# A change to a kernel

A Trainium2 kernel in raw Bass. Each change is traced through the code before it is run; then its result is given, and at the end why.

## The inputs

From the reference program:

~~~python
D_MODEL = 1024
BATCH = 1
SEQ = 256
DEPTH = 1
N_HEADS_A = 8
N_KV_HEADS_A = 2
HEAD_DIM_A = 64
IDX_HEADS = 8
IDX_DIM = 64
TOPK_MAX = 256
Q_BLOCK = 128
CONV_CH = 512
CONV_WIDTH = 31
N_MEM = 256
MEM_HEADS = 4
MEM_HEAD_DIM = 128
N_BRANCHES = 3
N_GROUPS = 4
EXPERTS_PER_GROUP = 8
N_EXPERTS = N_GROUPS * EXPERTS_PER_GROUP
TOP_K_INNER = 2
D_FF_EXPERT = 256
ROPE_THETA = 10000.0
EPS = 1e-6
SPLIT_SIZES = (
    N_HEADS_A * HEAD_DIM_A,
    N_KV_HEADS_A * HEAD_DIM_A,
    N_KV_HEADS_A * HEAD_DIM_A,
    IDX_HEADS * IDX_DIM,
    IDX_DIM,
    IDX_HEADS,
    2 * CONV_CH,
    MEM_HEADS * MEM_HEAD_DIM,
    N_BRANCHES * D_MODEL,
)
IN_COLS = sum(SPLIT_SIZES)
DEPTH_2 = 2
HEAD_DIM = 64
MIX_WIDTH = D_MODEL
ATT_Q_HEADS = (MIX_WIDTH // 2) // HEAD_DIM
ATT_KV_HEADS = 2
ATT_GROUP = ATT_Q_HEADS // ATT_KV_HEADS
ATT_WIDTH = ATT_Q_HEADS * HEAD_DIM
ATT_KV_WIDTH = ATT_KV_HEADS * HEAD_DIM
WINDOW = 128
BLOCK = 128
RWKV_HEADS = (MIX_WIDTH // 4) // HEAD_DIM
N_MOD = 9
def setup_inputs(seed=0):
    out = dict(first_inputs(seed))
    for name, value in second_inputs(seed + 1).items():
        if name != "x":
            out[name + "_2"] = value
    return out
def setup_inputs(seed=0):
    import zlib
    import numpy as np
    out = dict(_drawn_inputs(seed))
    spreads = {}
    factors = {'b_gate': 8.0,
     'ln_b': 4.933,
     'g_mem': 3.443,
     'g_qm': 8.0,
     'g_km': 3.572,
     'b_re': 8.0,
     'att_q_gain_2': 7.604,
     'att_k_gain_2': 7.569,
     'att_sinks_2': 12.271,
     'rwkv_w_w2_2': 8.0,
     'rwkv_a0_2': 3.63,
     'rwkv_a_w2_2': 4.054,
     'rwkv_k_k_2': 2.67,
     'rwkv_gn_w_2': 3.482,
     'rwkv_gn_b_2': 21.868}
    for name, (base, spread) in spreads.items():
        noise = np.random.default_rng([zlib.crc32(name.encode()), seed]).standard_normal(out[name].shape)
        drawn = base * np.exp(spread * noise) if base else spread * noise
        out[name] = __import__('jax').numpy.asarray(drawn.astype(out[name].dtype))
    for name, factor in factors.items():
        out[name] = (out[name] * factor).astype(out[name].dtype)
    return out
~~~

## The kernel

This version passes the check below. Parts that the changes do not touch are left out, as marked.

~~~python
import math
from contextlib import ExitStack
from dataclasses import dataclass
import numpy as np
import concourse.bass as bass
from concourse import mybir
P = 128
D = 1024
KD = D // P
T = 256
NT = T // P
EPS = 1e-6
# ... lines 13 to 24 left out
CHUNK = 64
# ... lines 26 to 32 left out
def _constants():
# ... lines 34 to 53 left out
    row, tok = p[:, None] % CHUNK, np.arange(CHUNK)[None, :]
    strict, incl = (row < tok).astype(np.float32), (row <= tok).astype(np.float32)
    eyes = (row == tok).astype(np.float32)
    levels = []
    for m in (1, 2, 4, 8, 16, 32):
        blk = row // (2 * m) == tok // (2 * m)
        levels.append((blk & (row % (2 * m) < m) & (tok % (2 * m) >= m)).astype(np.float32))
    reset = np.tile((np.arange(T) % CHUNK != 0).astype(np.float32), (P, 1))
# ... lines 62 to 65 left out
    parts = dict(ones=ones, small=small, eye=eye, half=half, rot=rot, dup0=dup0, dup1=dup1, cos=cos,
                 sin=sin, causal0=causal0, causal1=causal1, window1=window1, strict=strict, incl=incl, eyes=eyes,
                 reset=reset, before=(p[:, None] < p[None, :]).astype(np.float32),
                 iota=np.tile(p.astype(np.float32), (P, 1)), **{f"level{n}": v for n, v in enumerate(levels)})
    at, where = 0, {}
# ... lines 71 to 84 left out
SEMAPHORES = {
    "const_in": "constants", **{f"x_in{n}": "two chunks of the tokens' features" for n in range(KD // 2)},
    "mem_in": "the memory's features", "first_in": "the first norms' gains",
    "zeros": "zeros for products that nobody reads",
    "vectors_in": "the other small inputs", "const_more": "the other constants",
    **{f"slab{s}_in": "a weight slab in this slot" for s in range(SLOTS)},
    **{f"ada_in{r}": "a piece of w_ada in this place" for r in range(4)}, "out_written": "the result is in DRAM",
    "d_in0": "the down weights of an even unit", "d_in1": "those of an odd one",
    "for_act": "a product for ScalarE", "for_dve": "a product for VectorE", "for_gather": "a chunk of gathered h",
    "read_by_act": "ScalarE has read one and written what came of it",
    "read_by_dve": "VectorE has read one and written what came of it",
    "up_done": "gate|up of a step", "half_mid": "a unit's first four chunks of up weights are used",
    "tr_done": "a step's activations, turned", "down_done": "a unit's part of the output",
    "bank_done": "one of the first three banks of a part's output is complete",
    "scattered": "a group's output is added to its tokens", "c_in": "c in every partition",
    "y_done": "the recurrence's output is complete",
    "act_step": "a step of its own chain", "c_act": "silu(c) in every partition",
    "mem_sq": "squares of the memory", "mem_sum": "their sum over the chunks",
    "sq": "two chunks of squares, or one of the last two of a norm", "sq_pair": "the sum of two chunks of squares", "rs": "reciprocal norms", "ki_sq": "squares of the index key",
    "qka_sq": "squares of attention queries and key", "qkm_sq": "squares of memory queries and keys",
    "rl_ready": "rectified index logits", "glu_in": "conv value and gate", "att_exp": "exponentials and sums",
    "att_pT": "transposed probabilities", "oa_ready": "sparse attention output", "om_ready": "memory attention output",
    "swa_ready": "window attention output", "ob_ready": "conv branch output", "ob_gate": "its sigmoid", "memh_used": "memory keys and values are projected", "router_exp": "the router's exponentials",
    "silu_ready": "silu of a gate block", "praw_ready": "RWKV projections", "lora_in": "low-rank inputs",
    "sw_ready": "decay and rate sigmoids", "kk_sq": "squares of the removal key", "att_sq": "squares of q and k",
    "w_ready": "decay products", "sconv_in": "short conv inputs", "m1_ready": "first half of a doubling",
    "r_ready": "a chunk's right-hand side", "yc_sq": "squares of the centred output",
    "kdup_ready": "keys on both partition halves",
    "uhi_ready": "the high part of half of a unit's up weights", "dhi_ready": "that of its down weights",
    "gt_hi": "a step's turned activations, high part (or whole, for a gathered tile)",
    "hg_high": "the high part of a chunk of the gathered h", "y_copied": "half of a group's output, on chip",
    "tok_ready": "h by tokens",
    "h_high": "the high part of a chunk of the normalised residual",
    "in_high": "the high part of the first norm's output, then of a chunk of the gated sum",
    "ulo_ready": "the low part of half of a unit's up weights", "dlo_ready": "that of its down weights",
    "gt_lo": "a step's turned activations, low part", "hg_low": "a chunk of the gathered h, low part",
    "h_split": "both parts of a chunk of the normalised residual",
    "in_split": "both parts of the first norm's output, then of a chunk of the gated sum",
    "dve_step": "a step of its own chains", "hn": "a chunk of the normalised residual",
    "memh": "a chunk of the normalised memory", "memh_all": "all of it, its source is free",
    "rs_used": "the reciprocal norms are used", "ki_normed": "index key, normed", "idx_roped": "index queries and key",
    "qka_normed": "queries and key, normed", "rl_used": "rectified logits are used", "qa_roped": "queries, rotated",
    "ka_roped": "key, rotated", "dsa_mask": "the mask of selected keys", "qkm_normed": "memory queries and keys, normed",
    "conv_y": "convolution output", "att_max": "scaled scores and their maxima", "att_p": "probabilities",
    "yc_ready": "centred output", "yn_ready": "scaled output", "merged": "gated sum of the branches",
    "x_ready": "a chunk of the residual", "router_max": "the groups' maximum",
    "router_top2": "the two best experts' logits", "goh_ready": "each token's group, one-hot",
    "ids_ready": "the groups in the order of work", "perm_ready": "the gathering matrices",
    "cin_ready": "combine weights within a token's group", "cg_ready": "those of the gathered tokens",
    "phi_ready": "the high part of a slab of a split projection", "plo_ready": "and its low part",
    "gut": "a step's hidden activations", "ada_step": "128 sums of adaLN, a column",
    "state_ready": "the recurrent state",
    "pm_ready": "token-shifted projections", "kk_raw": "removal key before its norm", "cs_ready": "summed log decays",
    "kk_sum": "its clamped squared norm", "bonus_in": "r k r_k", "rwkv_in": "the recurrence's operands",
    "att_normed": "q and k, normed", "ab_ready": "the first coupling's operands",
    "att_rs": "reciprocal norms of q or k", "off_ready": "off-diagonal blocks", "solve_ready": "the inverses",
    "tt_ready": "the inverses of pairs", "u_ready": "a chunk's solution", "y_ready": "the output on chip", "y_mean": "its sums", "mix_ready": "RWKV output",
    "conv_ready": "short convolution's output",
}
SHORT_FIRST, OUT_EARLY = 2, 4
FFN_UNITS = 11
GATHER_PLACES = 3
GATES_PLAIN = 2
VALUES = P + 8
FIRST = P + 8
SCORES_AT = {2: (0, 1), 3: (2, 3), 4: (4, 5), 5: (6, 7)}
GATE_SLABS, OUT_SLABS, MIX_SLABS = (24 - GATES_PLAIN) // 2, 4, 6
STAGE1_SLABS = GATE_SLABS + OUT_SLABS
@dataclass
class Unit:
    kind: str
    group: int
    x: int
    seg: int
    u: int
    steps: list
    halves: list
def plan():
    kinds = [[("full", 0, x) for x in range(PER_GROUP)]
# ... lines 164 to 166 left out
    for seg, members in enumerate(kinds):
        here, s0 = [], s
        for n, (kind, group, x) in enumerate(members):
# ... lines 170 to 197 left out
COUPLED = {1: ("BT", "kap", "al", "strict"), 2: ("C1T", "be", "rho", "incl"), 3: ("C2T", "kap", "rho", "incl")}
class Seen:
    def __init__(self):
        self.n, self.i, self.per, self.at = {}, None, {}, {}
# ... lines 202 to 207 left out
        self.i, self.per, self.at = i, per, dict(self.n)
# ... lines 209 to 215 left out
def build(nc, a, out, dbg=None):
    F = mybir.dt.float32
# ... lines 218 to 223 left out
    with ctx:
        def sb(name, shape):
            return ctx.enter_context(nc.sbuf_tensor(name, shape, F))
        S = {name: ctx.enter_context(nc.semaphore(name)) for name in SEMAPHORES}
# ... lines 228 to 231 left out
        at, part = 0, {}
        for name, n in VECTORS:
            part[name] = vectors[:, at:at + n]
            at += n
        par0, par1, par2, taps, b_ada, bbc = (part[n] for n in ("par0", "par1", "par2", "taps", "b_ada", "bbc"))
        router = part["router"].rearrange("p (k c) -> p k c", k=KD)
        lora_wa, lora_g = (part[n].rearrange("p (l t) -> p l t", l=LAYERS) for n in ("lora_wa", "lora_g"))
# ... lines 239 to 256 left out
        bank = [ctx.enter_context(nc.psum_tensor(f"bank{i}", [P, 512], F)) for i in range(8)]
# ... lines 258 to 305 left out
        permT = [rsB[:, 0:T], rsB[:, T:2 * T], part["router"][:, 0:T]]
# ... lines 307 to 317 left out
        B2 = layout(0, q=(4, T), k=(T,), kdup=(2, T), v=(NT, P), praw=(8, 1 + T),
                    pm=(8, T), W=(2, T), gB=(2, T), sw=(2, T), csp=(2, T), Winv=(2, T), Wprev=(2, T), aa=(2, T),
                    kk=(2, T), al=(2, T), be=(2, T), kap=(2, T), rho=(2, T), bon=(2, T),
                    ysh=(8, T), AT=(2, 512), BT=(2, 512), Tm=(2, 512), TT=(2, 512), off=(2, 512),
                    M1=(2, 512), R=(T,), state=(2, P), cb=(2, T), cc=(2, T), ch=(2, T), cu=(2, 2 + T),
# ... lines 323 to 325 left out
        for n, name in enumerate(("vt", "bt", "kt", "negU")):
# ... lines 327 to 330 left out
        CB = 4 * CHUNK
        HALVES = (slice(0, CHUNK), slice(CHUNK, P))
# ... lines 333 to 336 left out
        def blocks(v):
            return v.rearrange("p (a b) -> p a b", b=CHUNK)
        decays = B2["sw"].offset - region[:, 0:1].offset
        for n, name in enumerate(("sc", "pr")):
# ... lines 341 to 398 left out
        def place(s):
            return bank[s % (2 if unit_of(s).seg == 0 else 4)]
# ... lines 401 to 408 left out
        GROUPS = [(t, h) for t in range(NT) for h in (0, 1, 4, 5)]
# ... lines 410 to 416 left out
        def _(pe):
            w = Seen()
            n_slab = [0]
            def mm(o, lhsT, rhs, start=False):
                return nc.tensor.matmul(o, lhsT, rhs, start=start, stop=True, skip_group_check=True)
            def product(consumer):
# ... lines 423 to 431 left out
                return bank[b]
# ... lines 433 to 437 left out
            def ring_free(b):
                who, k = next((r for n, r in reversed(list(enumerate(ring))) if n % RING == b), (None, 0))
# ... lines 440 to 478 left out
            def projection_split(w_hi, x_hi, x_lo):
                here = {}
                def block(b):
# ... lines 482 to 484 left out
                    cols = slice((b % 2) * P, (b % 2 + 1) * P)
# ... lines 486 to 494 left out
            def project_split(blocks, w_hi, x_hi, x_lo, paced=None, high=None, consumer="act"):
                for b in blocks:
                    if b % 2 == 0:
                        hi, lo = split_slab(b // 2, w_hi)
                    if paced and b == 0:
                        places = [product(consumer)[:, 0:T] for _ in range(2)]
                        for kc in range(KD):
                            pe.wait_ge(S[high], w(high))
                            for x, ps in enumerate(places):
                                cols = slice(x * P, (x + 1) * P)
# ... lines 505 to 507 left out
                            for x, ps in enumerate(places):
# ... lines 509 to 514 left out
                    cols = slice((b % 2) * P, (b % 2 + 1) * P)
# ... lines 516 to 548 left out
            def attention(groups, q, kdup, v, pr, pT, mem=False, sink=False):
# ... lines 550 to 571 left out
                def output(g):
# ... lines 573 to 588 left out
            def attend(groups, *args, **kw):
                scores, turn, output = attention(groups, *args, **kw)
# ... lines 591 to 893 left out
            own = attention(GROUPS, B1["qa"], B1["kdup"], B1["va"], B1["pr"], B1["pT"])
            mem = attention(MEM_GROUPS, B1["qm"], B1["km"], B1["vm"], B1["pr"], B1["pT"], mem=True)
            both = [(own, g) for g in range(len(GROUPS))] + [(mem, g) for g in range(len(MEM_GROUPS))]
            for i in range(len(both) + 2):
# ... lines 898 to 911 left out
                if i >= 2:
                    (_, _, output), g = both[i - 2]
                    output(g)
# ... lines 915 to 938 left out
            for n, (mat, t, c) in enumerate((("ones", 0, 0), ("ones", 1, 0), ("before", 0, 1), ("ones", 0, 2),
# ... lines 940 to 950 left out
            for group in ((0, 1), (2,)):
                ps = product("act")
                for n, i in enumerate(group):
# ... lines 954 to 969 left out
            for l in range(LAYERS):
                for part in range(2):
                    norm_sum_paired()
                    keep_warm(6)
                    if part == 0:
# ... lines 975 to 980 left out
                    short = projection(hT, 4, "act")
                    short(0)
# ... lines 983 to 1005 left out
                    for b in range(1, SHORT_FIRST):
                        short(b)
                    pe.wait_ge(S["ab_ready"], w("ab_ready"))
                    def coupling(left, right):
                        places = [product("dve") for _ in range(2)]
                        for x in range(4):
                            t, c = x // 2, x % 2
                            for rows in HALVES:
                                tok = slice(t * P + rows.start, t * P + rows.stop)
                                for g, heads in enumerate(HALVES):
                                    m = mm(places[g][rows, x * CHUNK:(x + 1) * CHUNK], V[left][heads, c, tok],
                                           V[right][heads, c, tok], x == 0)
                                    if x == 3 and rows.start:
                                        m.then_inc(S["for_dve"], 1)
                    def chunk_products(ps, left, right, at=0, first=True):
                        for x in range(4):
                            for rows in HALVES:
                                X = slice(x * CHUNK, (x + 1) * CHUNK)
                                m = mm(ps[rows, at + x * CHUNK:at + (x + 1) * CHUNK], left[rows, X],
                                       right[rows, X] if right is not None else C("eyes")[rows, :],
# ... lines 1026 to 1037 left out
                    scores, turn, output = attention(GROUPS, V["q"], V["kdup"], V["v"], V["pr"], V["pT"],
                                                      sink=True)
                    short(SHORT_FIRST)
# ... lines 1041 to 1043 left out
                    for lev in range(1, 6):
# ... lines 1045 to 1050 left out
                        if lev == 1:
# ... lines 1052 to 1054 left out
                            short(SHORT_FIRST + 1)
# ... lines 1056 to 1068 left out
                        if lev > 1:
                            output(lev - 2)
# ... lines 1071 to 1075 left out
                        for j in range(KD):
                            m = mm(ps[:, 0:P], last[0][:, j, (b % 2) * P:(b % 2 + 1) * P], hT[:, j, t * P:(t + 1) * P],
                                   j == 0)
                        m.then_inc(S["for_act"], 1)
                        if b % 2 and t:
                            used("for_act")
                    for c4 in range(T // CHUNK):
                        t, rows = c4 // 2, HALVES[c4 % 2]
                        tok = slice(c4 * CHUNK, (c4 + 1) * CHUNK)
                        X = [slice((2 * t + h // 2) * CHUNK, (2 * t + h // 2 + 1) * CHUNK) for h in range(4)]
                        if c4 == 0:
                            pe.wait_ge(S["solve_ready"], w("solve_ready"))
                        ps = product("act")
                        for h in range(4):
                            mm(ps[rows, h * 64:(h + 1) * 64], chunks("BT", h % 2)[rows, X[h]],
                               V["vt"][rows, t, h * 64:(h + 1) * 64], h == 0)
                        pe.wait_ge(S["state_ready"], w("state_ready"))
                        for c in range(2):
# ... lines 1094 to 1101 stand in the diff
                        for h in range(4):
                            m = mm(ps[rows, h * 64:(h + 1) * 64], inverse("TT", h % 2)[rows, X[h]],
                                   V["R"][rows, h * 64:(h + 1) * 64], h == 0)
                        m.then_inc(S["for_dve"], 1)
                        def outputs(left, right):
                            for h in range(4):
                                o = bank[7][HALVES[h % 2], (h // 2) * T + c4 * CHUNK:(h // 2) * T + (c4 + 1) * CHUNK]
                                m = mm(o, V[left][rows, t, h * 64:(h + 1) * 64], chunks(right, h % 2)[rows, X[h]])
                            return m
                        outputs("vt", "C2T")
# ... lines 1112 to 1122 stand in the diff
                        if c4 == 3:
                            m.then_inc(S["y_done"], 1)
                        if 5 + c4 < len(GROUPS):
                            scores(5 + c4)
                        output(4 + c4)
                    pe.wait_ge(S["swa_ready"], w("swa_ready"))
                    pe.wait_ge(S["conv_ready"], w("conv_ready"))
                    parts = [V["o"][:, j, :] for j in range(4)] + [V["yr"][:, j, :] for j in range(2)] \
                        + [V["cy"][:, j, :] for j in range(2)]
                    slabs, places = [], []
                    def out_early(b):
                        if b % 2 == 0:
                            slabs.append(arrive().rearrange("p (k c) -> p k c", k=KD))
                        places.append(product("dve"))
                        for j in (0, 1, 2, 3, 6, 7):
                            mm(places[b][:, 0:T], slabs[b // 2][:, j, (b % 2) * P:(b % 2 + 1) * P], parts[j], j == 0)
                    out_early(0)
                    pe.wait_ge(S["y_ready"], w("y_ready"))
                    mm(bank[7][:, :], C("half"), V["W"], True).then_inc(S["y_mean"], 1)
                    out_early(1)
                    pe.wait_ge(S["yc_sq"], w("yc_sq"))
                    pair_sum(sq[:, 0:2, :])
# ... lines 1145 to 1162 left out
        def _(act):
# ... lines 1164 to 1172 left out
            def take():
                act.wait_ge(S["for_act"], w("for_act"))
                return bank[next(banks)]
            def read(ins):
                ins.then_inc(S["read_by_act"], 1)
                w("read_by_act")
# ... lines 1179 to 1181 left out
            def evac(dst, src_cols=None, func=ACT.Copy, shape=None, **kw):
# ... lines 1183 to 1186 left out
                read(nc.scalar.activation(dst, src, func, **kw))
            def rsqrt_of(ps_ap, dst, scale, bias, sem=None):
# ... lines 1189 to 1193 left out
                read(ins)
# ... lines 1195 to 1197 left out
                started.add("rs")
# ... lines 1199 to 1217 left out
            def attention(groups, sc, pr, pT, o, mem=False, sink=None):
# ... lines 1219 to 1229 left out
                def turned(g):
                    n = 2 * width[groups[g][0]]
                    ps = take()
                    read(nc.scalar.activation(pT[:, g % 2, 0:n], ps[:, 0:n], ACT.Copy))
                    act.wait_ge(S["read_by_act"], w.n["read_by_act"])
                    act.sem_inc(S["att_pT"], 1)
                def output(g):
# ... lines 1237 to 1245 left out
                    read(nc.scalar.activation(dst, src.rearrange("p (a b) -> p a b", a=2), ACT.Copy))
                return exps, turned, output
            def attend(groups, sc, pr, pT, o, sem, **kw):
                exps, turned, output = attention(groups, sc, pr, pT, o, **kw)
                for g in range(len(groups) + 1):
                    if g < len(groups):
                        exps(g)
                    if g:
                        turned(g - 1)
                        output(g - 1)
# ... lines 1256 to 1290 left out
            def moe():
# ... lines 1292 to 1302 left out
                def copy_y(i):
# ... lines 1304 to 1306 left out
                    nc.scalar.activation(y_few[:, 0:512], bank[2][:, :], ACT.Copy).then_inc(S["y_copied"], 1)
                for kc in range(KD):
# ... lines 1309 to 1311 left out
                    nc.scalar.activation(hg_hi[:, kc, :], bank[2 + 2 * (kc % GATHER_PLACES)][:, 0:GS], ACT.Copy)\
# ... lines 1313 to 1368 left out
            for n, x in enumerate(range(0, KD, 2)):
# ... lines 1370 to 1390 left out
            read(nc.scalar.activation(B1["wi"], both[:, :, P:VALUES], ACT.Copy, scale=8 ** -0.5))
            def index_scores(g):
# ... lines 1393 to 1397 left out
                read(nc.scalar.activation(B1["rl"][:, g % 2, :, 0:wd],
# ... lines 1399 to 1465 left out
            own = attention(GROUPS, B1["sc"], B1["pr"], B1["pT"], B1["oa"])
            mem = attention(MEM_GROUPS, B1["sc"], B1["pr"], B1["pT"], B1["om"], mem=True)
            both = [(own, g) for g in range(len(GROUPS))] + [(mem, g) for g in range(len(MEM_GROUPS))]
            for i in range(len(both) + 2):
# ... lines 1470 to 1475 left out
                if i >= 2:
                    (_, _, output), g = both[i - 2]
                    output(g)
# ... lines 1479 to 1512 left out
            for l in range(LAYERS):
# ... lines 1514 to 1532 left out
                short = [V[dst][:, c, :] for dst in ("cb", "cc", "ch") for c in range(2)]
# ... lines 1534 to 1577 left out
                exps, turned, output = attention(GROUPS, V["sc"], V["pr"], V["pT"], V["o"], sink=l)
# ... lines 1579 to 1595 left out
                for c4 in range(4):
                    rows = HALVES[c4 % 2]
# ... lines 1598 to 1621 left out
        def _(dve):
# ... lines 1623 to 1628 left out
            def read(ins):
                ins.then_inc(S["read_by_dve"], 1)
                dve.wait_ge(S["read_by_dve"], w("read_by_dve"))
            def step(ins):
                ins.then_inc(S["dve_step"], 1)
                w("dve_step")
            def later(k=0):
                dve.wait_ge(S["dve_step"], w.n["dve_step"] - k)
# ... lines 1637 to 1639 left out
            def norm(src, gain, dst, sem="hn", bias=None, split=False, hi=h_hi, lo=h_lo):
                dve.wait_ge(S["rs"], w("rs"))
                for j in range(KD + 3):
                    if j < KD:
                        ins = V_.scalar_tensor_tensor(dst[:, j, :], src[:, j, :], gain(j), rsB[:, 0:T],
# ... lines 1645 to 1752 left out
            def ada_piece(seg, p):
                l, c0, _, rate = ADA_PLAN[seg]
                o, r = 72 * l + c0 + p, p % (2 * rate)
                part = (ffn_ada if seg else moe_ada)[r]
# ... lines 1757 to 1759 left out
            def add_output(seg, gate, name, k):
                for x in range(4):
# ... lines 1762 to 1770 left out
                    for d in (2 * x, 2 * x + 1):
                        V_.scalar_tensor_tensor(xT[:, d, :], bank[4 + x][:, (d % 2) * T:(d % 2 + 1) * T], gate(d),
                                                xT[:, d, :], ALU.mult, ALU.add).then_inc(S["x_ready"], 1)
                dve.wait_ge(S["x_ready"], w("x_ready", KD))
            def moe():
# ... lines 1776 to 1793 left out
                def copy_y(i):
# ... lines 1795 to 1797 left out
                    V_.tensor_copy(y_few[:, 512:1024], bank[3][:, :]).then_inc(S["y_copied"], 1)
# ... lines 1799 to 1869 left out
            def modulation(l, parts):
# ... lines 1871 to 1875 left out
                for s in parts:
                    tile, ga, _ = par_at(("g_ffn1_2", "g_mix_2", "g_ffn2_2")[s], l)
                    link(V_.scalar_tensor_tensor(modg[:, l * 6 + s, :],
                                                 ada[:, at + (3 * s + 1) * 8:at + (3 * s + 2) * 8],
                                                 1.0, tile[:, ga:ga + 8], ALU.add, ALU.mult))
                    f = 1.0 if s == 1 else 0.5
                    link(V_.tensor_scalar(modg[:, l * 6 + 3 + s, :],
                                          ada[:, at + (3 * s + 2) * 8:at + (3 * s + 3) * 8],
                                          1.0, f, ALU.add, ALU.mult))
# ... lines 1885 to 1889 left out
            for n in (4, 2, 1):
                link(V_.tensor_tensor(sq[:, 0:n, :], sq[:, 0:n, :], sq[:, n:2 * n, :], ALU.add))
# ... lines 1892 to 1902 left out
            def index_score(g):
# ... lines 1904 to 1906 left out
                for j in range(2):
# ... lines 1908 to 1911 left out
                    else:
                        link(V_.scalar_tensor_tensor(dst, src, wcol, dst, ALU.mult, ALU.add))
                dve.sem_inc(S["rl_used"], 1)
            def best_keys(t):
                wd = P * (t + 1)
                pick = B1["pick"][:, t, 0:wd]
                link(V_.tensor_tensor(pick, B1["score"][:, t, 0:wd], C(f"causal{t}"), ALU.add))
# ... lines 1919 to 1922 left out
                link(V_.scalar_tensor_tensor(B1["amask"][:, t, 0:wd], pick, -NEG, C(f"causal{t}"),
                                             ALU.mult, ALU.add))
# ... lines 1925 to 1932 left out
            for k in range(TAPS):
                if k in SCALES_AT:
                    later()
# ... lines 1936 to 1941 left out
                if k in ROPES_AT:
                    later()
# ... lines 1944 to 1950 left out
                for c in range(4):
                    src, tap = B1["u"][:, c, k:k + T], taps[:, k * 4 + c:k * 4 + c + 1]
                    if k == 0:
                        step(V_.tensor_scalar(B1["y"][:, c, :], src, tap, col("conv_b", c), ALU.mult, ALU.add))
                    else:
                        later(3)
                        step(V_.scalar_tensor_tensor(B1["y"][:, c, :], src, tap, B1["y"][:, c, :],
                                                     ALU.mult, ALU.add))
            later()
# ... lines 1960 to 1971 left out
            for c in range(4):
                ins = V_.scalar_tensor_tensor(B1["y"][:, c, :], ps[:, 0:T], -1.0 / 512, B1["y"][:, c, :],
                                              ALU.mult, ALU.add)
                if c < 3:
                    step(ins)
            later()
            read(ins)
# ... lines 1979 to 1985 left out
            later()
# ... lines 1987 to 1989 left out
            for c in range(4):
                m = V_.scalar_tensor_tensor(B1["ob"][:, c, :], B1["y"][:, c, :], col("ln_b", c), B1["ob"][:, c, :],
                                            ALU.add, ALU.mult)
# ... lines 1993 to 1995 left out
            def merge(br, d):
                ps = take()
                g = B1["gate"][:, br * KD + d, :]
                if br == 1:
                    read(V_.tensor_tensor(B1["merged"][:, d, :], g, ps[:, 0:T], ALU.mult))
                else:
                    read(V_.tensor_tensor(B1["tmp"][:, 0:T], g, ps[:, 0:T], ALU.mult))
                    link(V_.tensor_tensor(B1["merged"][:, d, :], B1["merged"][:, d, :], B1["tmp"][:, 0:T],
                                          ALU.add))
            own = attention(GROUPS, B1["sc"], B1["pr"], 64 ** -0.5, lambda t: B1["amask"][:, t, 0:P * (t + 1)])
            mem = attention(MEM_GROUPS, B1["sc"], B1["pr"], P ** -0.5, None, mem=True)
            both = [(own, g) for g in range(len(GROUPS))] + [(mem, g) for g in range(len(MEM_GROUPS))]
# ... lines 2008 to 2028 left out
            def residual(gate, ahead=None):
                for d in range(KD):
# ... lines 2031 to 2033 left out
                    if gate is None:
                        read(V_.tensor_tensor(xT[:, d, :], xT[:, d, :], ps[:, 0:T], ALU.add))
                    else:
                        read(V_.scalar_tensor_tensor(xT[:, d, :], ps[:, 0:T], gate(d), xT[:, d, :],
                                                     ALU.mult, ALU.add))
# ... lines 2039 to 2043 left out
            later()
# ... lines 2045 to 2051 left out
            read(V_.tensor_tensor(route2("lg", 36), ps[:, 0:128].rearrange("p (a b) -> p a b", a=2)[:, :, 0:36],
                                  b3(bbc[:, 0:36], NT), ALU.add))
# ... lines 2054 to 2056 left out
            later()
# ... lines 2058 to 2062 left out
            later()
# ... lines 2064 to 2074 left out
            link(V_.tensor_reduce(g0, g0m, AX, ALU.add))
            link(V_.tensor_scalar(id_up, iota4, g0, None, ALU.add))
            link(V_.tensor_scalar(id_wrap, id_up, 4.0, -4.0, ALU.is_ge, ALU.mult))
            link(V_.tensor_tensor(ids[0:1, 0:4], id_up[0:1, :], id_wrap[0:1, :], ALU.add))
            dve.sem_inc(S["ids_ready"], 1)
            read(V_.tensor_tensor(route2("place4", 4), ps[:, 4:12].rearrange("p (a b) -> p a b", a=2), route2("goh", 4),
                                  ALU.mult))
            router_low(1, KD)
            step(V_.tensor_reduce(route2("place", 1), route2("place4", 4), AX, ALU.add))
            link(V_.tensor_reduce(route2("gid", 1), route2("gid4", 4), AX, ALU.add))
            link(V_.tensor_scalar(route2("far", 1), route2("gid", 1), g0, None, ALU.subtract))
            link(V_.tensor_scalar(route2("wrap", 1), route2("far", 1), 0.0, 4.0, ALU.is_lt, ALU.mult))
            link(V_.tensor_tensor(route2("far", 1), route2("far", 1), route2("wrap", 1), ALU.add))
# ... lines 2088 to 2092 left out
            later()
            dve.sem_inc(S["perm_ready"], 1)
            for t in range(NT):
                step(V_.tensor_reduce(route("ein", t, 8), elog[:, t, :].rearrange("p (g e) -> p e g", g=N_GROUP),
                                      AX, ALU.add))
            later()
            for t in range(NT):
                step(V_.max(route("e8", t, 8), route("ein", t, 8)))
            later()
# ... lines 2102 to 2107 left out
            later()
# ... lines 2109 to 2111 left out
            link(V_.scalar_tensor_tensor(route2("d", 1), route2("e21", 1), 1.0, route2("gsum", 1), ALU.add, ALU.mult))
# ... lines 2113 to 2118 left out
            link(V_.tensor_tensor(route2("cin", 8), route2("cin", 8), second, ALU.add))
# ... lines 2120 to 2123 left out
            read(V_.tensor_copy(cg, ps[:, 0:24]))
            up_low(1)
            moe()
            for l in range(LAYERS):
# ... lines 2128 to 2131 left out
                def flat(nm):
                    return V[nm].rearrange("p a b -> p (a b)")
# ... lines 2134 to 2142 left out
                link(V_.memset(flat("state"), 0.0))
# ... lines 2144 to 2146 left out
                for b in (6, 7, 2, 3, 0, 1, 4, 5):
                    step(V_.scalar_tensor_tensor(V["pm"][:, b, :], V["ysh"][:, b, :], col("rwkv_mu_2", b, l),
                                                 V["praw"][:, b, 1:1 + T], ALU.mult, ALU.add))
                later()
# ... lines 2151 to 2154 left out
                later()
                dve.sem_inc(S["kk_raw"], 1)
                dve.wait_ge(S["sw_ready"], w("sw_ready"))
                for c in range(2):
                    step(V_.tensor_tensor_scan(V["cs"][:, c, :], C("reset"), V["sw"][:, c, :], 0.0, ALU.mult, ALU.add))
                later()
                link(V_.tensor_tensor(flat("csp"), flat("cs"), flat("sw"), ALU.subtract))
                dve.sem_inc(S["cs_ready"], 1)
                ps = take()
                read(V_.tensor_scalar(rsB[:, :], ps[:, :], 1e-24, float(2 ** KK_SHIFT), ALU.max, ALU.mult))
# ... lines 2165 to 2168 left out
                later()
                link(V_.scalar_tensor_tensor(k_, V["ysh"][:, 2:4, :], 1.0, k_, ALU.add, ALU.mult))
# ... lines 2171 to 2173 left out
                later()
                dve.sem_inc(S["bonus_in"], 1)
                dve.wait_ge(S["rs"], w("rs"))
                link(V_.tensor_tensor(flat("kk"), flat("kk"), rsB[:, :], ALU.mult))
                dve.sem_inc(S["rs_used"], 1)
                dve.wait_ge(S["w_ready"], w("w_ready"))
                step(V_.tensor_tensor(flat("al"), flat("kk"), flat("Wprev"), ALU.mult))
                step(V_.tensor_tensor(flat("csp"), flat("kk"), flat("aa"), ALU.mult))
                later()
                link(V_.tensor_tensor(flat("be"), flat("csp"), flat("Winv"), ALU.mult))
                dve.sem_inc(S["ab_ready"], 1)
                step(V_.tensor_tensor(V["kap"], k_, V["Winv"], ALU.mult))
                step(V_.tensor_tensor(V["rho"], r_, V["W"], ALU.mult))
                later()
                dve.sem_inc(S["rwkv_in"], 1)
                def couple(dst, mask):
                    for g in range(2):
                        ps = take()
                        read(V_.tensor_tensor(blocks(chunks(dst, g)), blocks(ps[:, 0:CB]), b3(C(mask), 4), ALU.mult))
# ... lines 2193 to 2203 left out
                read(V_.tensor_tensor(flat("bon"), ps[:, :], v_.rearrange("p a b -> p (a b)"), ALU.mult))
# ... lines 2205 to 2210 left out
                later()
# ... lines 2212 to 2214 left out
                for c in range(2):
                    for c4 in range(4):
                        step(V_.tensor_copy(tiny[:, 24 + c * 4 + c4:25 + c * 4 + c4],
                                            V["W"][:, c, (c4 + 1) * CHUNK - 1:(c4 + 1) * CHUNK]))
                later()
                scaled, probabilities = attention(GROUPS, V["sc"], V["pr"], 64 ** -0.5,
                                                  lambda t: C("causal0") if t == 0 else C("window1"), sink=l)
                for lev in range(1, 6):
# ... lines 2223 to 2225 left out
                    for g in range(2):
                        ps = take()
                        at = 0 if lev < 5 else CB
                        read(V_.tensor_tensor(V["Tm"][:, g, at:2 * CB], V["Tm"][:, g, at:2 * CB], ps[:, at:2 * CB],
# ... lines 2230 to 2233 left out
                        dve.sem_inc(S["solve_ready"], 1)
                    probabilities(lev - 1)
                def short_conv(c):
                    dve.wait_ge(S["sconv_in"], w("sconv_in"))
                    u, y = V["cu"][:, c, :], V["cy"][:, c, :]
                    link(V_.tensor_tensor(u[:, 2:2 + T], V["cc"][:, c, :], V["ch"][:, c, :], ALU.mult))
                    link(V_.tensor_scalar(y, u[:, 0:T], col("conv_w_2", c, l), None, ALU.mult))
                    for k in (1, 2):
                        link(V_.scalar_tensor_tensor(y, u[:, k:k + T], col("conv_w_2", 2 * k + c, l), y,
                                                     ALU.mult, ALU.add))
                    link(V_.tensor_tensor(y, y, V["cb"][:, c, :], ALU.mult))
                for c4 in range(4):
                    t, r0 = c4 // 2, (c4 % 2) * CHUNK
                    ps = take()
                    read(V_.tensor_scalar(V["negU"][r0:r0 + CHUNK, t, :], ps[r0:r0 + CHUNK, 0:T], -1.0, None, ALU.mult))
                    dve.sem_inc(S["u_ready"], 1)
                    if c4:
# ... lines 2251 to 2257 stand in the diff
                                                         ALU.mult, ALU.mult))
                        later()
                        dve.sem_inc(S["state_ready"], 1)
                    if 5 + c4 < len(GROUPS):
                        scaled(5 + c4)
                    if c4 == 2:
                        short_conv(0)
                short_conv(1)
                dve.sem_inc(S["conv_ready"], 1)
                dve.wait_ge(S["y_done"], w("y_done"))
                link(V_.tensor_copy(flat("W"), bank[7][:, :]))
                dve.sem_inc(S["y_ready"], 1)
                dve.wait_ge(S["y_mean"], w("y_mean"))
                link(V_.scalar_tensor_tensor(flat("W"), bank[7][:, :], -1.0 / 64, flat("W"), ALU.mult, ALU.add))
                dve.sem_inc(S["yc_ready"], 1)
                dve.wait_ge(S["rs"], w("rs"))
                for c in range(2):
                    step(V_.scalar_tensor_tensor(V["W"][:, c, :], V["W"][:, c, :], col("rwkv_gn_w_2", c, l),
                                                 rsB[:, c * T:(c + 1) * T], ALU.mult, ALU.mult))
                later()
                dve.sem_inc(S["rs_used"], 1)
                for c in range(2):
                    step(V_.scalar_tensor_tensor(V["W"][:, c, :], V["W"][:, c, :], col("rwkv_gn_b_2", c, l),
                                                 V["bon"][:, c, :], ALU.add, ALU.add))
                later()
                link(V_.tensor_tensor(flat("yr"), flat("W"), flat("gB"), ALU.mult))
# ... lines 2284 to 2291 left out
        def _(sp):
# ... lines 2293 to 2317 left out
            def stream(members, source, gate_sem=None):
# ... lines 2319 to 2323 left out
                for n, unit in enumerate(members):
# ... lines 2325 to 2386 left out
            def source(unit, which):
# ... lines 2388 to 2390 left out
                part = "w_ffn1" if unit.seg % 2 else "w_ffn2"
                m = a[part + ("_in_2" if which == "up" else "_out_2")]
# ... lines 2393 to 2405 left out
        def _(pool):
            w = Seen()
            def pair_squares():
                for x in range(3):
                    pool.wait_ge(S["sq"], w("sq"))
                    nc.gpsimd.tensor_tensor(sq[:, 2 * x, :], sq[:, 2 * x, :], sq[:, 2 * x + 1, :], ALU.add)\
# ... lines 2412 to 2423 left out
def slabs(v, blocks):
    rows = []
    for columns in blocks:
        b = np.concatenate([v[:, c0:c1] for c0, c1 in columns], axis=1)
        b = b.reshape(-1, P, b.shape[1]).transpose(1, 0, 2).reshape(P, -1)
        rows.append(np.pad(b, ((0, 0), (0, SLAB - b.shape[1]))))
    return np.concatenate(rows, axis=0)
# ... lines 2431 to 2440 left out
    row = np.concatenate([g["b_rg"][0], g["b_re"][0], g["att_sinks_2"].reshape(-1)])
# ... lines 2442 to 2490 left out
~~~

## The check

Each version is built for the chip and then run in the instruction-level simulator with its race detector on. The run must end, and the outputs must be finite and agree with the reference within bounds. A version can fail by a data race, a semaphore race, a deadlock, NaN or inf, wrong values, a read of memory that it has not written, or a refusal by the build. The simulator fills memory that was never written with NaN and refuses most reads of bytes that still belong to an earlier tile.

## Change 1, to the kernel above

~~~diff
--- before.py
+++ after.py
@@ -1094,8 +1094,9 @@
                             m = mm(ps[rows, c * P:(c + 1) * P], V["al"][:, c, tok], V["state"][:, c, :])
                         m.then_inc(S["for_act"], 1)
                         for c in range(2):
-                            mm(bank[7][:, c * T + c4 * CHUNK:c * T + (c4 + 1) * CHUNK], V["state"][:, c, :],
-                               V["rho"][:, c, tok], c4 == 0 and c == 0)
+                            for heads in HALVES:
+                                mm(bank[7][heads, c * T + c4 * CHUNK:c * T + (c4 + 1) * CHUNK],
+                                   V["state"][heads, c, heads], V["rho"][heads, c, tok], c4 == 0 and c == 0)
                         short_half(4 + c4 // 2, c4 % 2)
                         pe.wait_ge(S["r_ready"], w("r_ready"))
                         ps = product("dve")
@@ -1112,11 +1113,11 @@
                         pe.wait_ge(S["u_ready"], w("u_ready"))
                         if c4 < 3:
                             ps = product("dve")
-                            for c in range(2):
-                                mm(ps[:, c * P:(c + 1) * P], V["bt"][rows, t, c * P:(c + 1) * P],
-                                   V["negU"][rows, t, c * P:(c + 1) * P], c == 0)
-                                m = mm(ps[:, c * P:(c + 1) * P], V["kt"][rows, t, c * P:(c + 1) * P],
-                                       V["vt"][rows, t, c * P:(c + 1) * P])
+                            for x, (left, right) in enumerate((("kt", "vt"), ("bt", "negU"))):
+                                for h in range(4):
+                                    head = slice(h * CHUNK, (h + 1) * CHUNK)
+                                    m = mm(ps[HALVES[h % 2], (h // 2) * CHUNK:(h // 2 + 1) * CHUNK],
+                                           V[left][rows, t, head], V[right][rows, t, head], x == 0 and h < 2)
                             m.then_inc(S["for_dve"], 1)
                         turn(4 + c4)
                         m = outputs("negU", "C1T")
@@ -2251,7 +2252,13 @@
                         probabilities(4 + c4)
                     if c4 < 3:
                         ps = take()
-                        read(V_.tensor_tensor(flat("state"), ps[:, 0:T], flat("state"), ALU.add))
+                        for heads in HALVES:
+                            own = V["state"][heads, :, heads]
+                            step(V_.tensor_tensor(own, ps[heads, 0:P].rearrange("p (a b) -> p a b", a=2), own,
+                                                  ALU.add))
+                        later()
+                        dve.sem_inc(S["read_by_dve"], 1)
+                        w("read_by_dve")
                         for c in range(2):
                             step(V_.scalar_tensor_tensor(V["state"][:, c, :], V["state"][:, c, :],
                                                          tiny[:, 24 + c * 4 + c4:25 + c * 4 + c4], C("half"),
~~~

### Trace

1. Inventory, in diff order.
 - PE, carried state: two K=128 matmuls of `V["state"][:, c, :]` with `V["rho"][:, c, tok]` into bank 7 become four with K=M=64, per `c` and per `heads`. The start condition is still `c4 == 0 and c == 0`.
 - PE, state update: the 128x128 products into `ps[:, c*P:(c+1)*P]` become eight K=M=64 products into `ps[HALVES[h % 2], (h//2)*64:...]`, with kt/vt first and bt/negU second.
 - DVE, state add: one 256-column add closed by `read` becomes two 64-partition adds closed by `step`, then `later()`, `dve.sem_inc(S["read_by_dve"], 1)` and `w("read_by_dve")`.

2. Algebra of the first hunk. State for column pair c is 128x128. Dropping the cross blocks is right only if those blocks are zero. `link(V_.memset(flat("state"), 0.0))` zeroes them at the start. The new add touches only `V["state"][heads, :, heads]`, and the decay still multiplies by `C("half")`. The same constant is used in `mm(bank[7][:, :], C("half"), V["W"], True)` followed by `-1.0/64`, so it holds ones on the two 64x64 diagonal blocks. Cross blocks therefore stay 0. For output rows 64 to 127, the old sum over all 128 d had nonzero terms only for d in 64 to 127, which is what the new matmul sums.

3. Flags in bank 7, c4=0. c=0, heads 0:64 starts and clears the bits of quadrants 0 and 1, then sets columns 0:64. c=0, heads 64:128 starts: does it erase the bits just set? The Trainium skill's PSUM page states that the zero region is the bank times the quadrants written, so only quadrants 2 and 3 are cleared. c=1 has no start. Columns 256:320 have clear bits on all four quadrants after the two starts, so both halves overwrite. `outputs("vt", "C2T")` and `outputs("negU", "C1T")` then hit set bits at those same columns and accumulate.

4. Middle and last trips. For c4=2 the columns are 128:192 and 384:448, whose bits remain clear from c4=0, so the first write overwrites. For c4=3 the columns are 192:256 and 448:512. No later start touches bank 7 until `y_mean`, after `y_ready`. Every column is covered once by the state product and twice by `outputs`.

5. Row tiles in one bank. The new pair uses row tile 0 into quadrants 0 and 1, and row tile 64 into quadrants 2 and 3. The collision rule concerns different row tiles in the same bank and quadrant, and these quadrants are disjoint. `outputs` in the same trip uses row tile `rows`, and could reach quadrants just written by another tile. Between them stand `short_half`, the wait on `r_ready` and the `TT` products. `r_ready` follows ScalarE's handling of `ps`, whose signal precedes the new matmuls, so that wait alone does not prove they ended. Matmuls complete in program order, however, and `m.then_inc(S["for_dve"], 1)` on the TT products is followed by DVE writing negU and `u_ready`, so the negU outputs are certainly clear. For the vt outputs, the eight-contraction `short_half` products and four TT products lie between them and the new ones.

6. State update mapping. h=0: left features 0:64, right 0:64, output rows 0:64, columns 0:64. h=1: features 64:128, rows 64:128, columns 0:64. h=2: features 128:192, rows 0:64, columns 64:128. h=3: features 192:256, rows 64:128, columns 64:128. The DVE view `ps[heads, 0:P].rearrange("p (a b) -> p a b", a=2)` has shape [64, 2, 64] with a = h//2, matching `own` at `state[heads, a, heads]`. All 128 columns on all 128 rows are written before being read, and nothing outside them is read.

7. Flags there. At x=0, h=0 starts on quadrants 0 and 1, and h=1 starts on 2 and 3. h=2 and h=3 find clear bits at columns 64:128 and overwrite. At x=1 all four accumulate. All eight use the single row tile `rows`. Reordering kt/vt before bt/negU changes only fp32 rounding. negU is guarded by `pe.wait_ge(S["u_ready"], ...)` just above, and vt was already used by this point.

8. Signals for the bank. One `product("dve")` gets one `for_dve`, on the x=1, h=3 matmul. Matmuls finish in program order by the TensorE page, so all eight and the earlier reads of state have ended when `take()` returns. This also covers the overwrite of state against the rho and al readers.

9. DVE ordering. The adds raise `dve_step` twice, and `later()` waits for `w.n["dve_step"]`, the full count, before `sem_inc`. The sequencer thus raises `read_by_dve` after both completions, so PE cannot reuse the bank early. The decay steps follow the same wait, closing the same-engine read-after-write. The two adds touch partitions 0:64 and 64:128, so they need no order between themselves.

10. Mixed increments on `read_by_dve`: could a wait be met by a different increment? Every `read` waits for its own increment before continuing, so with n before the block, `sem_inc` gives n+1, and the next `read` gives n+2 only from an instruction issued later. `w("read_by_dve")` advances the local count by 1, so that next `read` waits for n+2. PE's ring expects one count per product and receives one.

11. Operand legality. Each add has one PSUM and one SBUF input, so no two-SBUF quadrant hazard arises. Starts are 0 and 64, fp32. Matmul operands both start at partition 0 or both at 64, and outputs start at 0 or 64.

12. Names. DVE's `own` formerly held the attention tuple, but `both` was built from it and consumed before the layer loop. PE's new `left`, `right`, `x`, `head` and `heads` do not feed a printed closure, since `coupling`, `chunk_products` and `outputs` bind theirs locally.

13. Weighing. No printed line leads to a fault. The riskiest new access is the pair of half-width adds releasing the PSUM bank through a bare `sem_inc`, closed by `later()` immediately before it. Next is the double start in bank 7, closed by quadrant-wise clearing. The forecast is that the run ends with matching values.

Verdict before the run: it passes the check (chance of passing: 88 in 100).

### Result

The version failed with a data race.

~~~text
PsumBankConflict: PSUM bank conflict (core 0): PE WRITE(bank7) and the earlier PE WRITE(bank7) both use PSUM bank 7, partitions 64-95, and nothing orders them: the earlier instruction is PE instruction #5412 and engine PE is only synchronized with PE instructions through #5408. PSUM collision: two Tensor Engine matmuls from different row tiles (stationary operands at SBUF partitions 64 and 0, tiling mode 64x64) write the same PSUM bank quadrant (partitions 64-127 and 64-127) without ordering. The PE array runs different row tiles of one tiling mode concurrently; on trn2 this is NRT error 1004 (PSUM_COLLISION) at 4 or more fp32 columns per matmul and silently wrong sums at 1-2 columns.
Prior Instruction I-6259 :  PE Matmult out=[dt.float32@bank7_set+33024:[[512, 64], [1, 64]]] in=[dt.float32@region_set+1651464:[[25616, 64], [1, 64]], dt.float32@region_set+1660872:[[25616, 64], [1, 64]]] start_tensor_calc=False stop_tensor_calc=True tile_size=(64, 64) tile_position=(64, 64) 
Current Instruction I-6277 :  PE Matmult out=[dt.float32@bank7_set+32768:[[512, 64], [1, 64]]] in=[dt.float32@region_set+3328:[[25616, 64], [1, 64]], dt.float32@region_set+12872:[[25616, 64], [1, 64]]] start_tensor_calc=False stop_tensor_calc=True tile_size=(64, 64) tile_position=(0, 64) 
~~~

## Trying a fix

I-6259 is the new state product for `c=1`, `heads` 64:128: row tile 64, bank 7 column 256. I-6277 is `outputs("vt", "C2T")` with `h=1` at `c4=0`: row tile 0, column 0. Both write partitions 64-127. `r_ready` orders PE only through #5408, likely the `al` product that signals `for_act`; #5412 follows it. Step 5 took intervening products for order. The K=64 split set this off, because the old K=128 products used another tiling mode. The same slip recurs one trip later: `outputs("negU", "C1T")` writes both partition halves from row tile `rows`, and only the next `r_ready` covers it. A repair needs waits on both sides: state products after `r_ready`, and vt outputs after `u_ready`, which follows the TT products. The eight update products share row tile `rows` and need nothing.

~~~diff
--- before.py
+++ after.py
@@ -1094,10 +1094,10 @@
                             m = mm(ps[rows, c * P:(c + 1) * P], V["al"][:, c, tok], V["state"][:, c, :])
                         m.then_inc(S["for_act"], 1)
+                        short_half(4 + c4 // 2, c4 % 2)
+                        pe.wait_ge(S["r_ready"], w("r_ready"))
                         for c in range(2):
                             for heads in HALVES:
                                 mm(bank[7][heads, c * T + c4 * CHUNK:c * T + (c4 + 1) * CHUNK],
                                    V["state"][heads, c, heads], V["rho"][heads, c, tok], c4 == 0 and c == 0)
-                        short_half(4 + c4 // 2, c4 % 2)
-                        pe.wait_ge(S["r_ready"], w("r_ready"))
                         ps = product("dve")
                         for h in range(4):
@@ -1110,6 +1110,6 @@
                                 m = mm(o, V[left][rows, t, h * 64:(h + 1) * 64], chunks(right, h % 2)[rows, X[h]])
                             return m
+                        pe.wait_ge(S["u_ready"], w("u_ready"))
                         outputs("vt", "C2T")
-                        pe.wait_ge(S["u_ready"], w("u_ready"))
                         if c4 < 3:
                             ps = product("dve")
~~~

`r_ready` then covers the previous trip's outputs before the new state products, and the TT products' `for_dve`, through DVE and `u_ready`, covers those products before either output group. Semaphore counts stay unchanged. State is still read before its update signal, and the first bank 7 writes still carry the starts. The remaining risk is a left-out use of bank 7 or a fault of the half-width adds hidden until now; both look small. Chance of passing: 88 in 100.

The patched version passed the check.

The run confirms that the patched order satisfies the race detector and keeps the values in bounds; it was not run on a chip. The patch cures the fault. It gives up overlap: state products now wait for `r_ready`, and vt outputs also wait for DVE's `negU`, more than the pair needs. "A repair needs waits on both sides" is therefore too strong for the reported pair: by the rule, an increment on the last state product and a PE wait for it before the vt outputs would order that pair. "only the next `r_ready` covers it" guesses at left-out waits, and no run tested that move alone. No other printed place needs mending.

## Why change 1 failed

The rule that decides is in the message and on the PSUM page: different row tiles of one tiling mode may not write one bank and quadrant unordered, even in disjoint columns. Before the change, K=128 state products were not another row tile of the 64x64 mode.

The PSUM page gives error 1004 for such overlap at this width. Whether this pair overlaps in time, with other matmuls between, was not run.

The trace in hindsight. Step 5 went wrong. It named the right pair, conceded that "that wait alone does not prove they ended", then let the pair go because `short_half` and TT products lie between. Intervening matmuls are not a wait, however many they are. Completion in program order does not by itself replace the synchronisation that the PSUM page demands between row tiles.

The printed order was enough: `m.then_inc(S["for_act"], 1)`, then the state products with no increment, then `r_ready`, then `outputs("vt", "C2T")`.

The step was right that `u_ready` clears the negU outputs of the same trip; the patched version puts the vt outputs behind that wait too. No step visited the reverse pair, negU outputs of one trip against state products of the next. `state_ready` does not order it, since it derives from a `for_dve` raised before those outputs. The patched version orders it with `r_ready`. Step 13's forecast fell with step 5.

To carry over. When a K=128 matmul is split into K=64 halves, list every writer of its PSUM bank by row tile and quadrant, and for each pair in one tiling mode that has differing row tiles and shares a quadrant, find an explicit drain between the two writes, or a wait before the later write that rests, directly or through another engine, on an increment attached to the earlier write or to a matmul after it. Intervening matmuls do not count, nor does a wait that rests only on an increment raised by a matmul before the earlier write.
